# A change to a kernel

A Trainium2 kernel in raw Bass. Each change is traced through the code before it is run; then its result is given, and at the end why.

## The inputs

From the reference program:

~~~python
D_MODEL = 1024
BATCH = 1
SEQ = 512
DEPTH = 1
CTX_LEN = 256
GRID_W = 64
D_MIX = D_MODEL
D_ATTN = D_MIX // 2
D_CONV = D_MIX - D_ATTN
HEAD_DIM = 64
N_Q_HEADS = D_ATTN // HEAD_DIM
N_KV_HEADS = 2
GROUP = N_Q_HEADS // N_KV_HEADS
ROPE_AXIS_DIM = HEAD_DIM // 2
ROPE_THETA = 10000.0
Q_BLOCK = 128
CONV_WIDTH = 31
CONV_PAD = (CONV_WIDTH - 1) // 2
EPS = 1e-6
Q_LO, Q_HI = 0, D_ATTN
K_LO, K_HI = Q_HI, Q_HI + N_KV_HEADS * HEAD_DIM
V_LO, V_HI = K_HI, K_HI + N_KV_HEADS * HEAD_DIM
ZA_LO, ZA_HI = V_HI, V_HI + D_ATTN
GLU_LO, GLU_HI = ZA_HI, ZA_HI + 2 * D_CONV
ZC_LO, ZC_HI = GLU_HI, GLU_HI + D_CONV
D_IN = ZC_HI
DEPTH_2 = 2
BLOCK_Q = 128
LN_EPS = 1e-5
N_SB_HEADS = D_MODEL // (2 * HEAD_DIM)
N_DSA_HEADS = D_MODEL // (2 * HEAD_DIM)
N_IDX_HEADS = 4
IDX_DIM = 64
DSA_TOPK_MAX = 256
N_DIFF_HEADS = D_MODEL // (2 * HEAD_DIM)
DIFF_DIM = HEAD_DIM
D_FF = ((-(-8 * D_MODEL // 3)) + 255) // 256 * 256
SB_W = N_SB_HEADS * HEAD_DIM
DSA_W = N_DSA_HEADS * HEAD_DIM
def setup_inputs(seed=0):
    out = dict(first_inputs(seed))
    for name, value in second_inputs(seed + 1).items():
        if name != "x":
            out[name + "_2"] = value
    return out
def setup_inputs(seed=0):
    import zlib
    import numpy as np
    out = dict(_drawn_inputs(seed))
    spreads = {}
    factors = {'ctx': 3.462,
     'b_mod': 3.222,
     'norm_w': 3.027,
     'q_norm_w': 8.0,
     'k_norm_w': 8.0,
     'conv_b': 7.337,
     'conv_ln_w': 4.039,
     'conv_ln_b': 8.0,
     'b_pw': 6.151,
     'b_mod_2': 3.605,
     'lam_q1_2': 5.914,
     'lam_k1_2': 4.616,
     'lam_q2_2': 4.326,
     'lam_k2_2': 8.0,
     'subln_g_2': 23.225}
    for name, (base, spread) in spreads.items():
        noise = np.random.default_rng([zlib.crc32(name.encode()), seed]).standard_normal(out[name].shape)
        drawn = base * np.exp(spread * noise) if base else spread * noise
        out[name] = jnp.asarray(drawn.astype(out[name].dtype))
    for name, factor in factors.items():
        out[name] = (out[name] * factor).astype(out[name].dtype)
    return out
~~~

## The kernel

This version passes the check below. Parts that the changes do not touch are left out, as marked.

~~~python
from contextlib import ExitStack
import numpy as np
import concourse.bass as bass
from concourse import mybir
ALU = mybir.AluOpType
ACT = mybir.ActivationFunctionType
AX = mybir.AxisListType
F32 = mybir.dt.float32
F32R = mybir.dt.float32r
BF16 = mybir.dt.bfloat16
I32 = mybir.dt.int32
P = 128
SEQ, CTX, D = 512, 256, 1024
TT, CT, KT = SEQ // P, CTX // P, D // P
HD = 64
NH, NKV = 8, 2
# ... lines 17 to 56 left out
LAMBDA_INIT = 0.8 - 0.6 * float(np.exp(-0.3))
# ... lines 58 to 64 left out
QUERY_AT = {5: 0, 6: 1, 7: 2, 8: 3}
FIRST_GROUPS = (0, 2, 1, 3, 4, 5)
ODD_COLS = ((0, 1024), (2048,), (256, 1280), (512, 1536), (768, 1792), (2560,))
# ... lines 68 to 73 stand in the diff
def slot_of(step):
    at = BEFORE
    for i, (a, b) in enumerate(FILL):
        at += a + b
# ... lines 78 to 86 left out
COPY_SLOT = {4 * h + (3 if h < 4 else 4): h for h in range(7)}
# ... lines 88 to 90 left out
FACTOR_SLOT = {i + 3: h for i, h in COPY_SLOT.items()}
# ... lines 92 to 107 left out
def program(nc, t, out):
    ctx = ExitStack()
    with ctx:
        def sb(name, shape, dt=F32):
            return ctx.enter_context(nc.sbuf_tensor(name, shape, dt))
        def sem(name):
            return ctx.enter_context(nc.semaphore(name))
# ... lines 115 to 117 left out
        uH = sb("uH", [P, KT, SEQ], F32R)
        uL = sb("uL", [P, KT, SEQ], F32R)
# ... lines 120 to 144 left out
        acc, X, modp = ps[:, 0:4, :], ps[:, 4:7, :], ps[:, 7, :]
# ... lines 146 to 157 left out
        nmx = small[:, 120:152]
# ... lines 159 to 162 left out
        vec_in, x_in, ctx_in, tab_in, out_sem = sem("vec_in"), sem("x_in"), sem("ctx_in"), sem("tab_in"), sem("out_sem")
        w_landed = [sem("w_landed0"), sem("w_landed1")]
        m_landed = [sem("m_landed0"), sem("m_landed1")]
        m_first = [sem(f"m_first{i}") for i in range(4)]
        hi_done, lo_done, chunk_done = sem("hi_done"), sem("lo_done"), sem("chunk_done")
        acc_read = [sem("acc_read0"), sem("acc_read1")]
        consts, vecT, cols_rd, cpad_rd = sem("consts"), sem("vecT"), sem("cols_rd"), sem("cpad_rd")
        tick_done, mrow_rd, msum_rd, modT, mod_rd = sem("tick_done"), sem("mrow_rd"), sem("msum_rd"), sem("modT"), sem("mod_rd")
        ssq_rd, rin_rd, rstd_rd, xn_rd, sc_rd = sem("ssq_rd"), sem("rin_rd"), sem("rstd_rd"), sem("xn_rd"), sem("sc_rd")
        xjob, x_read = sem("xjob"), sem("x_read")
        u_tmp, u_hi, u_lo = sem("u_tmp"), sem("u_hi"), sem("u_lo")
        ctx_read, sq_rd, qv_rd, qrs_rd, rope_rd, rope_v = [sem(n) for n in (
            "ctx_read", "sq_rd", "qv_rd", "qrs_rd", "rope_rd", "rope_v")]
        qkT, qk_hi, qk_lo = sem("qkT"), sem("qk_hi"), sem("qk_lo")
        s_rd, mx_rd, p_rd, t_rd, pt_rd, pv_rd, o_rd = [sem(n) for n in ("s_rd", "mx_rd", "p_rd", "t_rd", "pt_rd", "pv_rd", "o_rd")]
        conv_rd, cmean, cd_rd, csq_rd, cvar, crs, ct_rd = [sem(n) for n in (
            "conv_rd", "cmean", "cd_rd", "csq_rd", "cvar", "crs", "ct_rd")]
        oT = sem("oT")
        ax_rd, ang_rd, sin_rd, odd_in = sem("ax_rd"), sem("ang_rd"), sem("sin_rd"), sem("odd_in")
        rp_rd, odd_rp, zero_rd, ixT, ix_hi, ix_lo, ixs_rd, ixr_rd, ix_acc, msk_rd = [sem(n) for n in (
            "rp_rd", "odd_rp", "zero_rd", "ixT", "ix_hi", "ix_lo", "ixs_rd", "ixr_rd", "ix_acc", "msk_rd")]
        jobT, job_hi, job_lo = sem("jobT"), sem("job_hi"), sem("job_lo")
        z_rd, zmin_rd, zexp_rd, zln_rd, sp_rd, arg_rd, wgt_rd, sv_rd, so_rd = [sem(n) for n in (
            "z_rd", "zmin_rd", "zexp_rd", "zln_rd", "sp_rd", "arg_rd", "wgt_rd", "sv_rd", "so_rd")]
        ds_rd, dmx_rd, dp_rd, dt_rd, dpv_rd, do_rd = [sem(n) for n in ("ds_rd", "dmx_rd", "dp_rd", "dt_rd", "dpv_rd", "do_rd")]
        dpt_rd = [sem("dpt_rd0"), sem("dpt_rd1")]
        aoT, ao_hi, ao_lo = sem("aoT"), sem("ao_hi"), sem("ao_lo")
        ln_mean, ln_d, ln_sq, ln_var, ln_rs, ln_t = [sem(n) for n in (
            "ln_mean", "ln_d", "ln_sq", "ln_var", "ln_rs", "ln_t")]
# ... lines 192 to 199 stand in the diff
        fpt_rd = [sem("fpt_rd0"), sem("fpt_rd1")]
        sln_sq, sln_v, sln_rs = sem("sln_sq"), sem("sln_v"), sem("sln_rs")
        xn_v, out_tile = sem("xn_v"), sem("out_tile")
        fin_T, fin_v, fin_in, fin_g = sem("fin_T"), sem("fin_v"), sem("fin_in"), sem("fin_g")
        fin_dg, fin_mh, fin_ml, fin_sum = sem("fin_dg"), sem("fin_mh"), sem("fin_ml"), sem("fin_sum")
        vch, ach, gch = sem("vector_chain"), sem("scalar_chain"), sem("gpsimd_chain")
# ... lines 206 to 211 left out
        xtok, ctok, xn = overlay([("xtok", [P, TT, D], F32), ("ctok", [P, CT, D], F32), ("xn", [P, TT, D], F32)])
# ... lines 213 to 258 left out
        otok, = overlay([("otok", [P, TT, D], F32)])
# ... lines 260 to 262 left out
        def s3(name, shape, dt=F32):
            return o2.enter_context(nc.sbuf_tensor(name, shape, dt))
        T1 = s3("T1", [P, TT, 3 * D])
        pdf = s3("pdf", [P, 2, 2, SEQ])
        pdT = s3("pdT", [P, 2, SEQ])
        qkH = s3("qkH", [P, 2, 2, SEQ], F32R)
        qkL = s3("qkL", [P, 2, 2, SEQ], F32R)
# ... lines 270 to 276 stand in the diff
        k_lo, v_hi, za, glu, zc = 512, 768, 768, 1280, 2304
        def cut(w, c0, n=WCOL):
            return w[:, c0:c0 + n].rearrange("(k p) n -> p k n", p=P)
        sources = []
# ... lines 281 to 329 left out
        def acc_tile(eng, a, m):
            counted = a // 2 + 1 - (1 if a > N_PW + 1 else 0)
            eng.wait_ge(acc_read[a % 2], 2 * counted - 1 + m)
# ... lines 333 to 339 left out
        def odd_out(eng, p, tts):
            for tt in tts:
                eng.wait_ge(acc_read[tt % 2], odd_base[tt % 2] + 2 * p + tt // 2 + 1)
        even_base = {(NC1 - d) % 2: acc_count(NC1 - d) for d in (1, 2)}
# ... lines 344 to 349 stand in the diff
            counted = a // 2 + 1 - (1 if a > N_PW + 1 else 0)
            eng.wait_ge(acc_read[a % 2], 2 * counted)
        def square(L, x):
            return sqd[:, x] if L % 2 else sqs[:, x]
# ... lines 354 to 368 left out
        biasB = last_raw[:, 0:D]
        gain_diag = last_raw[:, D:2 * D].rearrange("p (k n) -> p k n", k=KT)
        gain_rows = tmp[0:96, :, :].rearrange("p a n -> p (a n)")
        gain_split = uL[0:96, 0:2, :].rearrange("p a n -> p (a n)")
        mean_split = wlo[0:96, NCH % 2, 0:SEQ]
        sum_all, sq_all = spd[:, 2], spd[:, 3]
        last_sq, last_var, last_root = nmx[:, 0:4], nmx[:, 4:8], nmx[:, 8:12]
# ... lines 376 to 380 left out
        def _(sp):
            def load_chunk(n):
                if n >= 2:
                    sp.wait_ge(lo_done, n - 1)
                src = sources[n]
                if halved(n):
                    for c, part in src:
                        w = part.shape[2]
                        sp.dma_start(wide[0][n % 2][:, :, w * c:w * c + w], part).then_inc(w_landed[n % 2], 16)
                    return
                dst = wT4[0] if n in N_POINT else (wide[0] if N_PW <= n < NC1 else wT[0])
                sp.dma_start(dst[n % 2][:, 0:src.shape[1], 0:src.shape[2]], src).then_inc(w_landed[n % 2], 16)
            def load_tick(g, kp):
                k = 4 * g + kp
                ahead = 4 if g < 4 else 2
                if k >= 4 * G_POOL + 2:
                    sp.wait_ge(msum_rd, msum_after(k - 2))
                elif k >= 4 and k not in (16, 17):
                    sp.wait_ge(tick_done, k - ahead + 1)
                src = t["w_mod"][0] if g < 6 else t["w_mod_2"][(g - 6) // 12]
                c0 = GW * (FIRST_GROUPS[g] if g < 6 else (g - 6) % 12)
                sp.dma_start(tick_slot(k), src[256 * kp:256 * kp + 256, c0:c0 + GW]
                             .rearrange("(k p) n -> p k n", p=P)).then_inc(m_first[k % 4] if g < 4 else m_landed[k % 2], 16)
            row = lambda ap: ap.rearrange("(r f) -> r f", f=P)
            for r, ap in ((VC, t["c"][0]), (VCC, t["c_ctx"]), (VC2, t["c_2"][0]), (VBM, t["b_mod"][0]),
# ... lines 406 to 408 left out
                sp.dma_start(vr1[r:r + v.shape[0], 0], v).then_inc(vec_in, 16)
            sp.dma_start(vr1[0:NV2, 1], t["b_mod_2"].rearrange("l (r f) -> (l r) f", f=P)).then_inc(vec_in, 16)
            for r, name in ((0, "ln_mix_g_2"), (16, "ln_mix_b_2"), (32, "ln_ffn_g_2"), (48, "ln_ffn_b_2")):
                sp.dma_start(vr1[r:r + 16, 2], t[name].rearrange("l (r f) -> (l r) f", f=P)).then_inc(vec_in, 16)
            sp.dma_start(cwr[0:TAPS, :], t["conv_w"][0]).then_inc(vec_in, 16)
            for tt in range(TT):
                sp.dma_start(xtok[:, tt], t["x"][0, tt * P:tt * P + P, :]).then_inc(x_in, 16)
            for kp in range(4):
                load_tick(0, kp)
            sp.dma_start(ctok[:, :, :], t["ctx"][0].rearrange("(t p) n -> p t n", p=P)).then_inc(ctx_in, 16)
# ... lines 419 to 423 left out
            sp.dma_start(ropet[:, 0], t["cos1"].rearrange("(t p) n -> p t n", p=P)).then_inc(tab_in, 16)
            sp.dma_start(ropet[:, 1], t["sin1"].rearrange("(t p) n -> p t n", p=P)).then_inc(tab_in, 16)
            sp.dma_start(qkw[:, 0], t["q_norm_w"].to_broadcast([P, HD])).then_inc(tab_in, 16)
            for tt in range(TT):
                sp.dma_start(posi[:, tt:tt + 1], t["positions_2"][0, tt * P:tt * P + P]
                             .rearrange("(p o) -> p o", o=1)).then_inc(tab_in, 16)
            sp.dma_start(ifr[:, :], t["inv2"].to_broadcast([P, 32])).then_inc(tab_in, 16)
            sp.dma_start(qkw[:, 1], t["k_norm_w"].to_broadcast([P, HD])).then_inc(tab_in, 16)
# ... lines 432 to 436 left out
            def up_loads(l):
                def tick_load(i, kp):
                    sp.wait_ge(msum_rd, 11 * i + msum_after(4 * 19 + kp - 2))
                    sp.dma_start(mraw[:, kp % 2], t["w_mod_2"][1][256 * kp:256 * kp + 256, bass.ds(i * GW + GW, GW)]
                                 .rearrange("(k p) n -> p k n", p=P)).then_inc(m_landed[kp % 2], 16)
                with sp.Fori(0, 10) as i:
                    for e, w in ((0, "w_gate_2"), (1, "w_up_2")):
                        p = (N_UP[l] + e) % 2
                        sp.wait_ge(lo_done, 2 * i + (N_UP[l] + e + 1))
                        sp.dma_start(wT[0][p], t[w][l][:, bass.ds(i * WCOL + WCOL, WCOL)]
# ... lines 447 to 454 left out
                            load_tick(29, kp)
            up_loads(0)
            for n in range(N_DN[0], N_UP[1]):
# ... lines 458 to 464 stand in the diff
            for n in range(N_DN[1], NCH - 2):
                load_chunk(n + 2)
                if n == N_DN[1] + 3:
                    sp.wait_ge(mod_rd, 30)
                    sp.dma_start(biasB, t["ln_ffn_b_2"][1:2, :].to_broadcast([P, D])).then_inc(fin_in, 16)
                    sp.wait_ge(h_lo, 23)
                    sp.dma_start(gain_rows, t["ln_ffn_g_2"][1:2, :].to_broadcast([96, D])).then_inc(fin_in, 16)
            for i in range(2 * TT):
                tt, half = i % 4, i // 4
                sp.wait_ge(fin_v, i + 1)
                sp.dma_start(out[0, tt * P:tt * P + P, half * 512:half * 512 + 512],
                             otok[:, tt, half * 512:half * 512 + 512]).then_inc(out_sem, 16)
            sp.wait_ge(out_sem, 32 * TT)
        @block.gpsimd
        def _(pool):
            g = nc.gpsimd
            n = [0]
            def link(ins):
                n[0] += 1
                ins.then_inc(gch, 1)
                pool.wait_ge(gch, n[0])
# ... lines 486 to 488 left out
            g.memset(onesD[:], 1.0 / D)
# ... lines 490 to 500 left out
            def sum_tick(kp, slot, before, i=None):
# ... lines 502 to 504 left out
                g.tensor_tensor(w, w, cpad[:, 2 * kp:2 * kp + 2, 2:3].to_broadcast([P, 2, GW]), ALU.mult).then_inc(msum_rd, 1)
# ... lines 506 to 527 left out
            for i in range(8):
                w, sl, e = (uH, uL)[i // 2 % 2], i // 4, i % 2
# ... lines 530 to 555 left out
            def turn_pair(r):
                odd_out(pool, PAIR_PIECE[r], range(4))
                for tt in range(TT):
                    if tt in TURN_DVE[r]:
                        continue
                    v = T1[:, tt, D + 512 * (r % 2):D + 512 * (r % 2) + 512].rearrange("p (h z f) -> p h z f", z=2, f=32)
                    one, two = v[:, :, 0, :], v[:, :, 1, :]
                    tm = [got[:, i, :].rearrange("p (h f) -> p h f", f=32) for i in range(4)]
                    cs, sn = [ropet[:, i, tt:tt + 1].to_broadcast([P, 8, 32]) for i in range(2)]
# ... lines 565 to 568 left out
                    link(g.tensor_tensor(one, tm[0], tm[1], ALU.subtract))
                    g.tensor_tensor(two, tm[2], tm[3], ALU.add).then_inc(odd_rp, 1)
                    pool.wait_ge(odd_rp, 4 * r - sum(len(TURN_DVE[p]) for p in range(r)) + sum(u not in TURN_DVE[r] for u in range(tt + 1)))
            def scale_head(h):
                pool.wait_ge(ob_rd, h + 1)
# ... lines 574 to 583 stand in the diff
            scale_head(0)
            turn_pair(2)
# ... lines 586 to 593 stand in the diff
        def _(pe):
            mm, tr = nc.tensor.matmul, nc.tensor.transpose
            pe.wait_ge(vec_in, 16 * 15)
            pe.wait_ge(consts, 1)
# ... lines 598 to 633 left out
            def input_tile(f):
# ... lines 635 to 645 left out
                elif f >= 3:
# ... lines 647 to 753 left out
            for n in range(N_PW):
                turn = TURN_AT.get(n)
                if N_Q <= n <= N_KV:
# ... lines 757 to 762 left out
                    by_token(pair[n % 2], n, TT, uH, uL, turn=turn).then_inc(chunk_done, 1)
# ... lines 764 to 917 left out
            pe.wait_ge(ixq_rd, 1)
# ... lines 919 to 1004 left out
            for h in range(NH):
# ... lines 1006 to 1012 left out
                if h + 2 < NH:
# ... lines 1014 to 1021 left out
            def dsa_scores(i):
# ... lines 1023 to 1029 left out
                q_h, q_l = uH[:, sl, q * P:q * P + P], uL[:, sl, q * P:q * P + P]
                k_h, k_l = uH[:, 1 + h % 2, 0:w], uL[:, 1 + h % 2, 0:w]
# ... lines 1032 to 1052 left out
            pe.wait_ge(wgt_rd, NH - 1)
# ... lines 1054 to 1056 left out
            sb_values(NH - 1)
            pe.wait_ge(so_rd, NH)
# ... lines 1059 to 1067 left out
                    pe.wait_ge(job_lo, 10 + sum(at < i for at in DSA_JOB))
                    turn_group(DSA_TURN[i])
            dsa_values(NS - 1)
            def mixer_out(l, src):
# ... lines 1072 to 1081 stand in the diff
            def near_mean(L):
                pe.wait_ge(ln_pre, L + 1)
                mm(X[:, 0, :], onesD[:], spare(L, 3), start=True, stop=True).then_inc(ln_m4, 1)
            def moments(L, a):
# ... lines 1086 to 1129 left out
            def out_product(L, l, n0):
                for j in range(4):
                    n = n0 + j
                    turn = OUT_TURN.get(j) if l == 0 else None
                    product(n, use_of(n), KT, 8 * l if not j else None, uH, uL, wT[1], wT[2], turn, ready=ao_lo,
                            near=L if j == 2 else None, ends=L if j == 3 else None)
                moments(L, use_of(n0 + 3))
            pe.wait_ge(do_rd, NH)
# ... lines 1138 to 1188 left out
            def odd_half(n):
# ... lines 1190 to 1195 left out
                for k in range(4 if p == 0 else 0):
# ... lines 1197 to 1203 left out
                    for tt in range(TT):
                        xs = slice(tt * P, tt * P + P)
                        last = mm(acc[:, tt, :], uL[:, kk, xs], h_[:, k], start=False, stop=(kk == KT - 1))
                        if kk == KT - 1 and tt < 3:
                            last.then_inc(odd_tile, 1)
# ... lines 1209 to 1211 left out
                for s_ in range(16 if p else 0):
# ... lines 1213 to 1219 left out
                    if kk == KT - 1 and tt < 3:
                        last.then_inc(odd_tile, 1)
# ... lines 1222 to 1224 left out
            def diff_job(h, e, bank):
# ... lines 1226 to 1230 left out
                pe.wait_ge(odd_vrp, sum(len(TURN_DVE[i]) for i in range(r + 1)))
# ... lines 1232 to 1235 left out
            def diff_scores(i):
# ... lines 1237 to 1240 left out
                if i > TAIL:
                    pe.wait_ge(fp_rd, i - 1)
                elif i >= 1:
                    pe.wait_ge(fp_rd, i)
# ... lines 1245 to 1315 left out
        def _(act):
            A = nc.scalar.activation
            n_ = [0]
            def link(ins):
                n_[0] += 1
                ins.then_inc(ach, 1)
                act.wait_ge(ach, n_[0])
# ... lines 1323 to 1421 left out
            def move(i):
# ... lines 1423 to 1425 left out
                A(ptT[:, i % 2, :], X[:, 0:2, :].rearrange("p a n -> p (a n)")[:, 0:768], ACT.Copy).then_inc(pt_rd, 1)
# ... lines 1427 to 1444 left out
            A(utp[:, 0, 0:SEQ], acc[:, 3, :], ACT.Ln, scale=2.0, bias=eps1).then_inc(crs, 1)
            act.wait_ge(crs, 1)
            A(utp[:, 0, 0:SEQ], utp[:, 0, 0:SEQ], ACT.Exp, scale=-0.5).then_inc(crs, 1)
            high(U_AT + 2, uH[:, 2])
            high(U_AT + 3, uH[:, 3])
            for j in range(4):
# ... lines 1451 to 1453 left out
                A(tmp[:, i % 2], cy[:, j], ACT.Silu, bias=cols[:, VLB + j:VLB + j + 1],
                  scale=cols[:, VLW + j:VLW + j + 1]).then_inc(u_tmp, 1)
                high(i, yH[:, j])
            def turned(i):
                high(U_B2 + i, uH[:, i])
                A(xT[:, i], xT[:, i], ACT.Copy, scale=ALPHA).then_inc(ax_rd, 1)
# ... lines 1460 to 1476 left out
            def even_tile_out(p, tt):
                if tt < 3:
                    act.wait_ge(even_tile, 3 * p + tt + 1)
# ... lines 1480 to 1482 left out
                A(T0[:, tt, c0:c0 + w], acc[:, tt, 0:w], ACT.Copy).then_inc(acc_read[0], 1)
# ... lines 1484 to 1492 left out
            def index_highs():
                for j in range(3):
                    act.wait_ge(ixT, j + 1)
                    if j < 2:
                        A(ixH[:, j], X[:, j, :], ACT.Copy, scale=0.125).then_inc(ix_hi, 1)
                    else:
                        A(izH[0:HD, 0], X[0:HD, j, :], ACT.Copy)
                        A(izH[HD:P, 1], X[HD:P, j, :], ACT.Copy).then_inc(ix_hi, 1)
# ... lines 1501 to 1516 left out
            def job_high(j, sl, bank, keys):
                act.wait_ge(jobT, j + 1)
                if keys:
                    A(uH[0:HD, sl + 1], ps[0:HD, bank, :], ACT.Copy)
                    A(uH[HD:P, sl + 2], ps[HD:P, bank, :], ACT.Copy).then_inc(job_hi, 1)
                else:
                    A(uH[:, sl], ps[:, bank, :], ACT.Copy, scale=0.125).then_inc(job_hi, 1)
# ... lines 1524 to 1532 left out
            def sb_softplus(h):
# ... lines 1534 to 1539 left out
                A(w, w, ACT.Exp, scale=-1.0).then_inc(zexp_rd, 1)
# ... lines 1541 to 1551 left out
            for h in range(NH):
# ... lines 1553 to 1559 left out
                if h + 2 < NH:
# ... lines 1561 to 1569 left out
            def dsa_exps(i):
# ... lines 1571 to 1574 left out
                A(ptd[:, i % 2, 0:w], ps[:, 4 + i % 3, 0:w], ACT.Exp, bias=nmx[:, i:i + 1],
                  accum_out=rsum[:, i:i + 1]).then_inc(dp_rd, 1)
            def dsa_move(i):
# ... lines 1578 to 1581 left out
                A(ptdT[:, i % 2, 0:w], ps[:, i % 2, 0:w], ACT.Copy).then_inc(dpt_rd[i % 2], 1)
# ... lines 1583 to 1587 left out
                if i in DSA_JOB:
                    dsa_high(DSA_JOB[i])
                if i + 2 < NS:
                    dsa_exps(i + 2)
# ... lines 1592 to 1598 stand in the diff
                        act.wait_ge(ln_d, 4 * L + x + 1)
                    else:
                        acc_tile(act, a - (x < 6), x % 2)
                    A(square(L, x), xT[:, x], ACT.Square).then_inc(ln_sq, 1)
# ... lines 1603 to 1616 left out
            def norm(L, n):
# ... lines 1618 to 1621 left out
                A(rs, rs, ACT.Exp, scale=-0.5).then_inc(ln_rs, 1)
# ... lines 1623 to 1629 left out
                for x in range(8):
                    act.wait_ge(ln_t, 16 * L + x + 9)
                    A(xT[:, x], xT[:, x], ACT.Identity, bias=fcol[:, L, 3, x:x + 1],
                      scale=fcol[:, L, 2, x:x + 1]).then_inc(ax_rd, 1)
            def last_root_steps():
                act.wait_ge(ln_mean, 4)
                A(mean_split, X[0:96, 0, :], ACT.Copy, scale=-1.0 / 32).then_inc(fin_mh, 1)
# ... lines 1637 to 1641 left out
                A(last_root, last_root, ACT.Exp, scale=-0.5).then_inc(ln_rs, 1)
# ... lines 1643 to 1646 left out
            def feed_forward(l):
                n0, a0 = N_UP[l], use_of(N_UP[l])
                with act.Fori(0, 11) as i:
# ... lines 1650 to 1654 left out
                    A(whi[:, p, :], wraw[:, p, :], ACT.Copy).then_inc(hi_done, 1)
# ... lines 1656 to 1658 left out
                    A(whi[:, p, :], wraw[:, p, :], ACT.Copy).then_inc(hi_done, 1)
                    act.wait_ge(acc_read[(a0 + 1) % 2], 2 * i + acc_count(a0 + 1))
                    A(hH[:, :, :].rearrange("p k n -> p (k n)")[:, bass.ds(i * 1024, 1024)],
                      tmp[:, :, :].rearrange("p k n -> p (k n)"), ACT.Copy).then_inc(h_hi, 1)
                for n in range(N_DN[l], N_DN[l] + 12):
# ... lines 1664 to 1677 left out
                    if l and n == N_DN[l] + 8:
                        act.wait_ge(fin_in, 32)
                        A(gain_split, gain_rows, ACT.Copy).then_inc(fin_g, 1)
# ... lines 1681 to 1685 left out
            def odd_tile_out(p, tt):
                if tt < 3:
                    act.wait_ge(odd_tile, 3 * p + tt + 1)
                else:
                    act.wait_ge(chunk_done, N_ODD + 2 * p + 2)
                if p in PAIR_PIECE:
# ... lines 1692 to 1694 left out
                    c0 = D + 512 * (r % 2)
                else:
                    c0 = 2 * D + 512 * (p // 5)
                A(T1[:, tt, c0:c0 + 512], acc[:, tt, :], ACT.Copy).then_inc(acc_read[0], 1)
# ... lines 1699 to 1701 left out
            def diff_high(h, e, bank):
                if h >= 2:
                    act.wait_ge(fs_rd, 4 * h - 4)
                act.wait_ge(jobT, 13 + 2 * h + e + 1)
                A(qkH[:, h % 2, e], ps[:, bank, :], ACT.Copy, scale=1.0 if e else 0.125).then_inc(job_hi, 1)
            def diff_exps(i):
                w = (ROWS[i % 4] + 1) * P
                act.wait_ge(fmx_rd, i + 1)
                if i >= 2:
                    act.wait_ge(ft_rd, i - 1)
                for c in range(2):
                    A(pdf[:, i % 2, c, 0:w], ps[:, s_bank(i) + c, 0:w], ACT.Exp, bias=fmx[:, 2 * (i % 4) + c:2 * (i % 4) + c + 1],
                      accum_out=rsum[:, i - i % 4 + ROWS[i % 4]:i - i % 4 + ROWS[i % 4] + 1] if c == 0 else fsum[:, i % 4:i % 4 + 1]).then_inc(fp2_rd if c == 0 else fp_rd, 1)
            def diff_move(i):
                w = (ROWS[i % 4] + 1) * P
                act.wait_ge(ft_rd, i + 1)
                if i >= 2:
                    act.wait_ge(fpv_rd, i - 1)
                A(pdT[:, i % 2, 0:w], ps[:, p_bank(i), 0:w], ACT.Copy).then_inc(fpt_rd[i % 2], 1)
# ... lines 1721 to 1727 stand in the diff
                if h >= 1:
                    act.wait_ge(osum_rd, h)
                A(osq[:, :], outb[:, h % 2, :], ACT.Square).then_inc(osq_rd, 1)
            def diff_root(h):
                ms = nmx[:, 4 * h:4 * h + 4]
                act.wait_ge(sln_sq, h + 1)
                A(ms, ms, ACT.Ln, scale=1.0 / P, bias=eps2).then_inc(sln_v, 1)
                act.wait_ge(sln_v, h + 1)
                A(ms, ms, ACT.Exp, scale=-0.5).then_inc(sln_rs, 1)
# ... lines 1737 to 1740 left out
            act.wait_ge(lam_rd, 1)
            nc.scalar.preload_act_table_set(LOG_EXP)
            A(lam[:, 0:2], lam[:, 0:2], ACT.Exp).then_inc(lam_rd, 1)
# ... lines 1744 to 1771 left out
            diff_copy(NH - 1)
            diff_square(NH - 1)
            mixer_high(1, range(3))
            mixer_high(1, range(3, 5))
            diff_root(NH - 1)
# ... lines 1777 to 1782 left out
        def _(dve):
            V = nc.vector
            n_ = [0]
            def link(ins):
                n_[0] += 1
                ins.then_inc(vch, 1)
                dve.wait_ge(vch, n_[0])
            def split_low(n):
                dve.wait_ge(hi_done, n + 1)
                V.tensor_tensor(wlo[:, n % 2, :], wraw[:, n % 2, :], whi[:, n % 2, :].bitcast(F32),
                                ALU.subtract).then_inc(lo_done, 1)
            def group_columns(g):
                dve.wait_ge(modT, g + 1)
                if g < 6:
# ... lines 1797 to 1799 left out
                    V.tensor_tensor(o, src, b.unsqueeze(2).to_broadcast([P, 4, 2]), ALU.add).then_inc(mod_rd, 1)
# ... lines 1801 to 1804 left out
            def low(i, dst, hi):
                dve.wait_ge(u_hi, i + 1)
                V.tensor_tensor(dst, tmp[:, i % 2, 0:dst.shape[-1]], hi.bitcast(F32), ALU.subtract).then_inc(u_lo, 1)
# ... lines 1808 to 1871 left out
            def query_low(j):
                dve.wait_ge(qk_hi, j + 3)
                V.tensor_tensor(qL[:, j], oTp[j], qH[:, j].bitcast(F32), ALU.subtract).then_inc(qk_lo, 1)
# ... lines 1875 to 2180 left out
            def index_lows():
                for j in range(3):
                    dve.wait_ge(ix_hi, j + 1)
                    if j < 2:
                        V.scalar_tensor_tensor(ixL[:, j], X[:, j, :], 0.125, ixH[:, j].bitcast(F32),
                                               ALU.mult, ALU.subtract).then_inc(ix_lo, 1)
                    else:
                        V.tensor_tensor(izL[0:HD, 0], X[0:HD, j, :], izH[0:HD, 0].bitcast(F32), ALU.subtract)
                        V.tensor_tensor(izL[HD:P, 1], X[HD:P, j, :], izH[HD:P, 1].bitcast(F32),
                                        ALU.subtract).then_inc(ix_lo, 1)
# ... lines 2191 to 2250 left out
            def job_low(j, sl, bank, keys):
                dve.wait_ge(job_hi, j + 1)
                if keys:
                    V.tensor_tensor(uL[0:HD, sl + 1], ps[0:HD, bank, :], uH[0:HD, sl + 1].bitcast(F32), ALU.subtract)
                    V.tensor_tensor(uL[HD:P, sl + 2], ps[HD:P, bank, :], uH[HD:P, sl + 2].bitcast(F32),
                                    ALU.subtract).then_inc(job_lo, 1)
                else:
                    V.scalar_tensor_tensor(uL[:, sl], ps[:, bank, :], 0.125, uH[:, sl].bitcast(F32),
                                           ALU.mult, ALU.subtract).then_inc(job_lo, 1)
# ... lines 2260 to 2281 left out
            for h in range(NH):
                steps = range(TOPK_SB[h], TOPK_SB[h + 1])
                if h + 1 < NH:
# ... lines 2285 to 2306 left out
            def dsa_max(i):
                w = (i % 4 + 1) * P
                dve.wait_ge(ds_rd, i + 1)
                V.tensor_reduce(nmx[:, i:i + 1], ps[:, 4 + i % 3, 0:w], AX.X, ALU.max, negate=True).then_inc(dmx_rd, 1)
# ... lines 2311 to 2316 left out
            def dsa_out(h):
                dve.wait_ge(dpv_rd, 4 * h + 4)
                link(V.reciprocal(rinv[:, 4 * h:4 * h + 4], rsum[:, 4 * h:4 * h + 4]))
                V.tensor_tensor(T0[:, :, 512 + h * HD:512 + h * HD + HD],
                                ps[:, 2 + 5 * (h % 2), 0:256].rearrange("p (t d) -> p t d", t=4),
                                rinv[:, 4 * h:4 * h + 4].unsqueeze(2).to_broadcast([P, 4, HD]), ALU.mult).then_inc(do_rd, 1)
            dsa_max(0)
            dsa_max(1)
            sb_out(NH - 1)
# ... lines 2326 to 2340 left out
                if i >= 25:
                    sum_step(17, i - 25)
            sum_step(17, 7)
            dsa_out(NH - 1)
# ... lines 2345 to 2351 stand in the diff
                bias = cols[:, (VLMB, VLFB)[L % 2] + 8 * l:(VLMB, VLFB)[L % 2] + 8 * l + 8]
                f = [fcol[:, L, i] for i in range(4)]
                if L < 3:
                    sc_, sh = (mod(l, 4), mod(l, 3)) if L % 2 == 0 else (mod(1, 1), mod(1, 0))
# ... lines 2356 to 2404 left out
            def norm(L, n):
                sq, var, R = spare(L, 3), spare(L, 2), X[:, 2, :]
                def centred(x):
                    V.tensor_tensor(xT[:, x], xT[:, x], X[:, 0, :], ALU.subtract).then_inc(ln_t, 1)
                def low_part(x):
                    i = U_LN[L] + x
                    dve.wait_ge(u_hi, i + 1)
                    V.scalar_tensor_tensor(uL[:, x], tmp[:, i % 2], fcol[:, L, 1, x:x + 1], uH[:, x].bitcast(F32),
                                           ALU.add, ALU.subtract).then_inc(u_lo, 1)
                dve.wait_ge(ln_row, L + 1)
                dve.wait_ge(ln_var, L + 1)
                V.tensor_tensor(var, X[:, 1, :], sq, ALU.subtract).then_inc(ln_v, 1)
# ... lines 2417 to 2434 left out
            def last_norm():
# ... lines 2436 to 2442 left out
                V.scalar_tensor_tensor(mean_split[64:96], X[64:96, 0, :], -1.0 / 32, mean_split[64:96].bitcast(F32),
                                       ALU.mult, ALU.subtract).then_inc(fin_ml, 1)
                dve.wait_ge(ln_row, 4)
                V.tensor_tensor(last_var, X[:, 1, 0:4], last_sq, ALU.subtract).then_inc(ln_v, 1)
# ... lines 2447 to 2455 left out
            def feed_forward(l):
# ... lines 2457 to 2461 left out
                with dve.Fori(0, 11) as i:
# ... lines 2463 to 2468 left out
                    V.tensor_tensor(wlo[:, p, :], wraw[:, p, :], whi[:, p, :].bitcast(F32), ALU.subtract).then_inc(lo_done, 1)
# ... lines 2470 to 2475 left out
                    V.tensor_tensor(wlo[:, p, :], wraw[:, p, :], whi[:, p, :].bitcast(F32), ALU.subtract).then_inc(lo_done, 1)
                    dve.wait_ge(h_hi, i + (11 * l + 1))
                    fl = [w[:, :, :].rearrange("p k n -> p (k n)")[:, bass.ds(i * 1024, 1024)] for w in (hL, hH)]
                    V.tensor_tensor(fl[0], tmp[:, :, :].rearrange("p k n -> p (k n)"), fl[1].bitcast(F32),
                                    ALU.subtract).then_inc(h_lo, 1)
# ... lines 2481 to 2487 left out
                for j in range(4):
                    for c in range(3):
# ... lines 2490 to 2504 left out
                        if l and j == 3 and c == 0:
                            dve.wait_ge(fin_g, 1)
                            V.tensor_tensor(gain_split[32:64], gain_rows[32:64], gain_split[32:64].bitcast(F32), ALU.subtract)
# ... lines 2508 to 2514 left out
            def odd_tile_out(p, tt):
                if tt < 3:
                    dve.wait_ge(odd_tile, 3 * p + tt + 1)
                else:
                    dve.wait_ge(chunk_done, N_ODD + 2 * p + 2)
                if p in PAIR_PIECE:
# ... lines 2521 to 2523 left out
                    c0 = D + 512 * (r % 2)
                else:
                    c0 = 2 * D + 512 * (p // 5)
                V.tensor_copy(T1[:, tt, c0:c0 + 512], acc[:, tt, :]).then_inc(acc_read[1], 1)
            def odd_low(e, half):
                n = N_ODD + e + 2
                c = slice(1024 * half, 1024 * half + 1024)
                if half == 0:
                    dve.wait_ge(hi_done, n + 1)
                    V.tensor_tensor(wlo[:, n % 2, c], wraw[:, n % 2, c], whi[:, n % 2, c].bitcast(F32), ALU.subtract)
                else:
                    V.tensor_tensor(wlo[:, n % 2, c], wraw[:, n % 2, c], whi[:, n % 2, c].bitcast(F32),
                                    ALU.subtract).then_inc(lo_done, 1)
            def turn_pair(r, tt):
                odd_out(dve, PAIR_PIECE[r], (tt,))
                v = T1[:, tt, D + 512 * (r % 2):D + 512 * (r % 2) + 512].rearrange("p (h z f) -> p h z f", z=2, f=32)
                one, two = v[:, :, 0, :], v[:, :, 1, :]
                tm = [tmp[:, i // 2, 256 * (i % 2):256 * (i % 2) + 256].rearrange("p (h f) -> p h f", f=32) for i in range(4)]
                cs, sn = [ropet[:, i, tt:tt + 1].to_broadcast([P, 8, 32]) for i in range(2)]
# ... lines 2543 to 2546 left out
                V.tensor_tensor(one, tm[0], tm[1], ALU.subtract)
                V.tensor_tensor(two, tm[2], tm[3], ALU.add).then_inc(odd_vrp, 1)
                dve.wait_ge(odd_vrp, 1 + sum(len(TURN_DVE[p]) for p in range(r)) + TURN_DVE[r].index(tt))
            def diff_low(h, e, bank):
                dve.wait_ge(job_hi, 13 + 2 * h + e + 1)
                if e:
                    V.tensor_tensor(qkL[:, h % 2, e], ps[:, bank, :], qkH[:, h % 2, e].bitcast(F32),
                                    ALU.subtract).then_inc(job_lo, 1)
                else:
                    V.scalar_tensor_tensor(qkL[:, h % 2, e], ps[:, bank, :], 0.125, qkH[:, h % 2, e].bitcast(F32),
                                           ALU.mult, ALU.subtract).then_inc(job_lo, 1)
            def diff_max(i):
                w = (ROWS[i % 4] + 1) * P
                dve.wait_ge(fs_rd, i + 1)
                if i >= 4:
                    dve.wait_ge(fp_rd, i - 3)
                V.tensor_reduce(fmx[:, 2 * (i % 4):2 * (i % 4) + 2], ps[:, s_bank(i):s_bank(i) + 2, 0:w], AX.X, ALU.max,
                                negate=True).then_inc(fmx_rd, 1)
            def diff_combine(i):
                w = (ROWS[i % 4] + 1) * P
                f = finv[:, i % 4:i % 4 + 1]
                dve.wait_ge(fp_rd, i + 1)
# ... lines 2569 to 2573 left out
                V.scalar_tensor_tensor(p0, p1, f, p0, ALU.mult, ALU.add).then_inc(fa_rd, 1)
            def head_mean(h):
                ms = nmx[:, 4 * h:4 * h + 4]
                V.reciprocal(rinv[:, 4 * h:4 * h + 4], rsum[:, 4 * h:4 * h + 4]).then_inc(dinv_rd, 1)
                dve.wait_ge(osq_rd, h + 1)
                V.tensor_reduce(ms, osq[:, :].rearrange("p (t n) -> p t n", t=TT), AX.X, ALU.add).then_inc(osum_rd, 1)
                dve.wait_ge(osum_rd, h + 1)
                dve.wait_ge(dinv_rd, h + 1)
                link(V.tensor_tensor(ms, ms, rinv[:, 4 * h:4 * h + 4], ALU.mult))
                V.tensor_tensor(ms, ms, rinv[:, 4 * h:4 * h + 4], ALU.mult).then_inc(sln_sq, 1)
            def head_factor(h):
# ... lines 2585 to 2595 stand in the diff
            split_low(N_ODD + 3)
            turn_pair(0, 2)
            turn_pair(0, 3)
            dve.wait_ge(lam_rd, 2)
            link(V.tensor_tensor(lam[:, 2:3], lam[:, 1:2], lam[:, 0:1], ALU.subtract))
            link(V.tensor_scalar(lam[:, 3:4], lam[:, 2:3], -LAMBDA_INIT, None, ALU.add))
# ... lines 2602 to 2609 left out
            for i in range(NS):
# ... lines 2611 to 2629 left out
                    odd_low(LOW_SLOT[i], 1)
                if i in MEAN_SLOT:
                    head_mean(MEAN_SLOT[i])
                if i in TURN_SLOT:
# ... lines 2634 to 2649 stand in the diff
            norm(2, N_UP[1] + 1)
            feed_forward(1)
_INS = ["x", "c", "ctx", "c_ctx", "w_mod", "b_mod", "norm_w", "w_in", "q_norm_w", "k_norm_w", "conv_w", "conv_b",
        "conv_ln_w", "conv_ln_b", "w_pw", "b_pw", "w_out", "c_2", "positions_2", "w_mod_2", "b_mod_2",
        "w_in_even_2", "w_out_even_2", "w_in_odd_2", "lam_q1_2", "lam_k1_2", "lam_q2_2", "lam_k2_2", "subln_g_2",
# ... lines 2655 to 2663 left out
def kernel(**inputs):
# ... lines 2665 to 2675 left out
    out = nc.dram_tensor("out_0_dram", (1, SEQ, D), _mybir.dt.float32, kind="ExternalOutput").ap()
# ... lines 2677 to 2679 left out
~~~

## The check

Each version is built for the chip and then run in the instruction-level simulator with its race detector on. The run must end, and the outputs must be finite and agree with the reference within bounds. A version can fail by a data race, a semaphore race, a deadlock, NaN or inf, wrong values, a read of memory that it has not written, or a refusal by the build. The simulator fills memory that was never written with NaN and refuses most reads of bytes that still belong to an earlier tile.

## Change 1, to the kernel above

~~~diff
--- before.py
+++ after.py
@@ -68,6 +68,7 @@
 PAIR_PIECE = (0, 2, 3, 4)
 TURN_DVE = ((2, 3), (2, 3), (3,), (3,))
 TAIL = 17
+POOL_HEADS = 4
 FILL = ((6, 6), (6, 6), (4, 4)) + 10 * ((3, 4),) + 3 * ((4, 4),) + ((2, 0),) + 15 * ((0, 0),)
 BEFORE = 64
 assert BEFORE + sum(a + b for a, b in FILL) == 192
@@ -192,8 +193,8 @@
         ln_pre, ln_m4, ln_sh, ln_pair, ln_six, ln_row, ln_v, half_done = [sem(n) for n in (
             "ln_pre", "ln_m4", "ln_sh", "ln_pair", "ln_six", "ln_row", "ln_v", "half_done")]
         h_hi, h_lo = sem("h_hi"), sem("h_lo")
-        lam_rd, fs_rd, fmx_rd, fp_rd, fa_rd, ft_rd, fpv_rd, fo_rd, fo_half = [sem(n) for n in (
-            "lam_rd", "fs_rd", "fmx_rd", "fp_rd", "fa_rd", "ft_rd", "fpv_rd", "fo_rd", "fo_half")]
+        lam_rd, fs_rd, fmx_rd, fp_rd, fa_rd, ft_rd, fpv_rd, fo_rd, subg_rd = [sem(n) for n in (
+            "lam_rd", "fs_rd", "fmx_rd", "fp_rd", "fa_rd", "ft_rd", "fpv_rd", "fo_rd", "subg_rd")]
         odd_tile, odd_vrp, ob_rd, osq_rd, osum_rd, fac_rd, fo_last, even_tile, ixq_rd = [sem(n) for n in (
             "odd_tile", "odd_vrp", "ob_rd", "osq_rd", "osum_rd", "fac_rd", "fo_last", "even_tile", "ixq_rd")]
         dq_rd, dinv_rd, fp2_rd, wsc_rd = sem("dq_rd"), sem("dinv_rd"), sem("fp2_rd"), sem("wsc_rd")
@@ -270,7 +271,7 @@
         got = s3("got", [P, 4, 256])
         outb = s3("outb", [P, 2, 512])
         osq = s3("osq", [P, 512])
-        subg = s3("subg", [P, P])
+        subg = s3("subg", [P, 1])
         lv = s3("lv", [P, 4, HD])
         o2.close()
         w_in, w_out, w_pw = t["w_in"][0], t["w_out"][0], t["w_pw"][0]
@@ -344,6 +345,11 @@
         def even_out(eng, p, tts):
             for tt in tts:
                 eng.wait_ge(acc_read[tt % 2], even_base[tt % 2] + 2 * p + tt // 2 + 1)
+        def head_scaled(eng, h):
+            if h < POOL_HEADS:
+                eng.wait_ge(fo_rd, h + 1)
+            else:
+                eng.wait_ge(fo_last, h + 1 - POOL_HEADS)
         def slot_full(eng, n):
             eng.wait_ge(w_landed[n % 2], landed(n))
         def acc_gone(eng, a):
@@ -458,7 +464,7 @@
                 load_chunk(n + 2)
                 if n == N_ODD:
                     sp.wait_ge(chunk_done, N_ODD)
-                    sp.dma_start(subg[:, :], t["subln_g_2"].to_broadcast([P, P])).then_inc(odd_in, 16)
+                    sp.dma_start(subg[:, :], t["subln_g_2"][0].rearrange("(p o) -> p o", o=1)).then_inc(odd_in, 16)
                     for k, name in enumerate(("lam_q1_2", "lam_k1_2", "lam_q2_2", "lam_k2_2")):
                         sp.dma_start(lv[:, k], t[name].to_broadcast([P, HD])).then_inc(odd_in, 16)
             up_loads(1)
@@ -574,10 +580,7 @@
                 pool.wait_ge(fac_rd, h + 1)
                 o = outb[:, h % 2, :].rearrange("p (t n) -> p t n", t=TT)
                 f = nmx[:, 4 * h:4 * h + 4].unsqueeze(2).to_broadcast([P, TT, P])
-                g.tensor_tensor(o, o, f, ALU.mult).then_inc(fo_half, 1)
-                pool.wait_ge(fo_half, h + 1)
-                g.tensor_tensor(T1[:, :, h * P:h * P + P], o, subg[:, :].unsqueeze(1).to_broadcast([P, TT, P]),
-                                ALU.mult).then_inc(fo_rd, 1)
+                g.tensor_tensor(T1[:, :, h * P:h * P + P], o, f, ALU.mult).then_inc(fo_rd, 1)
             far_half(1, A_DN[0] + 3)
             turn_pair(0)
             turn_pair(1)
@@ -586,8 +589,7 @@
             scale_head(1)
             scale_head(2)
             turn_pair(3)
-            for h in range(3, NH - 1):
-                scale_head(h)
+            scale_head(3)
             far_half(2, use_of(N_ODD + 15))
             far_half(3, A_DN[1] + 3)
         @block.tensor
@@ -1072,10 +1074,8 @@
                 for k in range(KT):
                     if k >= 3:
                         pe.wait_ge(ao_lo, 8 * l + k - 2)
-                    if l and k < KT - 1:
-                        pe.wait_ge(fo_rd, k + 1)
-                    elif l:
-                        pe.wait_ge(fo_last, 1)
+                    if l:
+                        head_scaled(pe, k)
                     for tt in range(TT):
                         last = tr(X[:, k % 3, tt * P:tt * P + P], src[:, tt, k * P:k * P + P], ident[:])
                     last.then_inc(aoT, 1)
@@ -1592,7 +1592,11 @@
             def mixer_high(l, ks=range(KT)):
                 for k in ks:
                     act.wait_ge(aoT, 8 * l + k + 1)
-                    A(uH[:, k], X[:, k % 3, :], ACT.Copy).then_inc(ao_hi, 1)
+                    if l:
+                        act.wait_ge(subg_rd, 1)
+                        A(uH[:, k], X[:, k % 3, :], ACT.Copy, scale=subg[:, 0:1]).then_inc(ao_hi, 1)
+                    else:
+                        A(uH[:, k], X[:, k % 3, :], ACT.Copy).then_inc(ao_hi, 1)
             def squares(L, a, xs):
                 for x in xs:
                     if x < 4:
@@ -1721,7 +1725,7 @@
             def diff_copy(h):
                 act.wait_ge(fpv_rd, 4 * h + 4)
                 if h >= 2:
-                    act.wait_ge(fo_rd, h - 1)
+                    head_scaled(act, h - 2)
                 A(outb[:, h % 2, :], ps[:, 7, :], ACT.Copy).then_inc(ob_rd, 1)
             def diff_square(h):
                 act.wait_ge(ob_rd, h + 1)
@@ -2345,7 +2349,12 @@
             def mixer_low(l, ks=range(KT)):
                 for k in ks:
                     dve.wait_ge(ao_hi, 8 * l + k + 1)
-                    V.tensor_tensor(uL[:, k], X[:, k % 3, :], uH[:, k].bitcast(F32), ALU.subtract).then_inc(ao_lo, 1)
+                    if l:
+                        dve.wait_ge(subg_rd, 1)
+                        V.scalar_tensor_tensor(uL[:, k], X[:, k % 3, :], subg[:, 0:1], uH[:, k].bitcast(F32),
+                                               ALU.mult, ALU.subtract).then_inc(ao_lo, 1)
+                    else:
+                        V.tensor_tensor(uL[:, k], X[:, k % 3, :], uH[:, k].bitcast(F32), ALU.subtract).then_inc(ao_lo, 1)
             def fold(L):
                 l = L // 2
                 gain = cols[:, (VLMG, VLFG)[L % 2] + 8 * l:(VLMG, VLFG)[L % 2] + 8 * l + 8]
@@ -2585,11 +2594,16 @@
                 ms = nmx[:, 4 * h:4 * h + 4]
                 dve.wait_ge(sln_rs, h + 1)
                 V.tensor_tensor(ms, ms, rinv[:, 4 * h:4 * h + 4], ALU.mult).then_inc(fac_rd, 1)
+            def head_scale(h):
+                o = outb[:, h % 2, :].rearrange("p (t n) -> p t n", t=TT)
+                f = nmx[:, 4 * h:4 * h + 4].unsqueeze(2).to_broadcast([P, TT, P])
+                dve.wait_ge(fac_rd, h + 1)
+                V.tensor_tensor(T1[:, :, h * P:h * P + P], o, f, ALU.mult).then_inc(fo_last, 1)
             dve.wait_ge(odd_in, 80)
             pr = lv[:, 0:4:2, :]
             link(V.tensor_tensor(pr, pr, lv[:, 1:4:2, :], ALU.mult))
             V.tensor_reduce(lam[:, 0:2], pr, AX.X, ALU.add).then_inc(lam_rd, 1)
-            link(V.tensor_scalar(subg[:, :], subg[:, :], 1.0 - LAMBDA_INIT, None, ALU.mult))
+            V.tensor_scalar(subg[:, :], subg[:, :], 1.0 - LAMBDA_INIT, None, ALU.mult).then_inc(subg_rd, 1)
             split_low(N_ODD + 2)
             odd_tile_out(0, 1)
             odd_tile_out(0, 3)
@@ -2634,16 +2648,13 @@
                     turn_pair(*TURN_SLOT[i])
                 if i in FACTOR_SLOT:
                     head_factor(FACTOR_SLOT[i])
+                    if FACTOR_SLOT[i] >= POOL_HEADS:
+                        head_scale(FACTOR_SLOT[i])
             mixer_low(1, range(2))
             head_mean(NH - 1)
             mixer_low(1, range(2, 5))
             head_factor(NH - 1)
-            o = outb[:, 1, :].rearrange("p (t n) -> p t n", t=TT)
-            f = nmx[:, 4 * NH - 4:4 * NH].unsqueeze(2).to_broadcast([P, TT, P])
-            dve.wait_ge(fac_rd, NH)
-            link(V.tensor_tensor(o, o, f, ALU.mult))
-            V.tensor_tensor(T1[:, :, D - P:D], o, subg[:, :].unsqueeze(1).to_broadcast([P, TT, P]),
-                            ALU.mult).then_inc(fo_last, 1)
+            head_scale(NH - 1)
             mixer_low(1, range(5, 8))
             split_low(N_ODD + 13)
             out_steps(2, 1, N_ODD + 12)
~~~

### Trace

1. Hunks in order.
 - `POOL_HEADS = 4` is added.
 - Semaphore `fo_half` becomes `subg_rd`.
 - `subg` shrinks from `[P, P]` to `[P, 1]`.
 - `head_scaled(eng, h)` is new: `fo_rd` for h < 4, `fo_last` otherwise.
 - The DMA of `subln_g_2` becomes one value per partition, still on `odd_in`.
 - `scale_head` on Pool becomes one multiply from `outb` into `T1`.
 - Pool runs heads 0 to 3 only.
 - `mixer_out` on PE waits with `head_scaled`.
 - `mixer_high` and `mixer_low` multiply by `subg[:, 0:1]` when `l` is 1.
 - `diff_copy` waits with `head_scaled(act, h - 2)`.
 - DVE gains `head_scale`. The `subg` scaling loses its `link` and increments `subg_rd`.
 - The slot loop calls `head_scale` for h >= 4, and the tail calls it for head 7.

2. Is the gain still applied to the right index? Before, `subg[:, :].unsqueeze(1)` multiplied column n of each 128-wide head by gain n, tokens on partitions. Now `mixer_out` transposes `src[:, tt, k * P:k * P + P]` into `X[:, k % 3, ...]`, so partition p of `X` is column k*128+p, feature p of head k. `subg[p, 0]` is gain p from `t["subln_g_2"][0].rearrange("(p o) -> p o", o=1)`. The old `to_broadcast([P, P])` and the surrounding `[1, 128]` style fit `[0]` yielding 128 values; the declaration itself is left out. The factor `1.0 - LAMBDA_INIT` is applied once to `subg`. All eight heads share one gain, so k = 0, 4 and 7 get the same product as before.

3. The high and low split: ACT writes g*X rounded into `uH`; DVE writes `X*g - uH`, with `ALU.mult, ALU.subtract` in the right order. Layer 0 takes the old branches. The sum of the parts is g*X to about fp32 rounding, the same scheme as `diff_low` with 0.125.

4. Operand legality. ACT takes `scale=subg[:, 0:1]`, a `[128, 1]` SBUF pointer; the Trainium skill says scale may be a per-partition pointer with the data in PSUM or SBUF. The function is Copy, and the printed pointer scales are on Identity and Silu; a pointer scale on Copy is not printed. The skill mentions special operand handling for Copy but no ban on a pointer scale, so a small doubt remains. The DVE form has one PSUM tensor, one SBUF tensor and an SBUF pointer, so the limit of one PSUM tensor input holds. `head_scale` has two SBUF inputs, both starting at partition 0, so no quadrant hang.

5. Who writes `subg` before its reads? SP counts five increments: one `subg` plus four `lv`, 5*16 = 80, matching `dve.wait_ge(odd_in, 80)`. The in-place `tensor_scalar` follows that wait and increments `subg_rd` to 1. ACT and DVE both wait `subg_rd` 1 before their reads. Did the removed `link` protect something else? DVE's next reads of `lam` wait `lam_rd` 2, and the `link` on `pr` precedes the reduce. The counter in `link` and its wait move together, so skipping one call leaves no missing `vch` value.

6. Smaller `subg` moves `lv` down by up to 508 bytes. Could `lv` land on bytes still used by an earlier tenant? Those bytes belonged to the old `subg` or `lv`, both first written after `sp.wait_ge(chunk_done, N_ODD)`. Both DMAs still follow that wait, so the new footprint is a subset guarded identically.

7. Slots by hand. `COPY_SLOT` is `4 * h + (3 if h < 4 else 4)`: heads 0 to 6 at 3, 7, 11, 15, 20, 24, 28. `FACTOR_SLOT` adds 3: 6, 10, 14, 18, 23, 27, 31. With 32 steps (four per head) DVE calls `head_scale` at 23, 27 and 31 for heads 4, 5 and 6, then head 7 in the tail. `fo_last` therefore goes 1, 2, 3, 4; only DVE increments it, in order. `fo_rd` goes 1 to 4 from Pool alone.

8. The waits. `diff_copy(2)` asks `fo_rd` 1, `diff_copy(5)` asks `fo_rd` 4, `diff_copy(6)` asks `fo_last` 1, `diff_copy(7)` asks `fo_last` 2. PE at k = 0 asks `fo_rd` 1, at k = 3 asks 4, at k = 4 asks `fo_last` 1, at k = 7 asks 4. Every target is reached exactly. A left-out wait on `fo_rd` above 4 would hang; none is printed, and both printed consumers were converted.

9. Does a circle form? ACT's copy of head 6 at slot 28 needs DVE slot 23, which needs `sln_rs` 5 from ACT's root for head 4; the old `head_factor(4)` already needed that root in the same slot. Copy 7 needs slot 27. In the tail DVE runs `mixer_low` 0 and 1, the mean, `mixer_low` 2 to 4, factor 7, `head_scale(7)`. ACT runs `diff_copy(7)`, `diff_square(7)`, `mixer_high` 0 to 4, `diff_root(7)`. PE up to k = 4 needs only `fo_last` 1, and k = 7 needs 4, set before DVE reaches `mixer_low` 5. No circle closes.

10. Is `head_scale` ordered behind the ACT write of `outb` without `ob_rd`? `head_mean(h)` on DVE waits `osq_rd` h+1; ACT increments it with `diff_square(h)`, issued after ACT's own `act.wait_ge(ob_rd, h + 1)`. The chain reaches DVE. `nmx` is written by `head_factor`, and `head_scale` waits `fac_rd` h+1, meeting the skill's warning that DVE issue order alone does not make a same-engine read safe.

11. Slot reuse in `outb`: copy 6 overwrites slot 0 after `fo_last` 1, the completed read of head 4; copy 7 does likewise with head 5. Heads 2 and 3 are covered by `fo_rd` 3 and 4. Pool no longer writes `outb` in place, so losing `fo_half` loses no dependency; its next `turn_pair` touches `got` and columns from `D` up, disjoint from 0 to 1023.

12. `T1` columns 512 to 1023 are now written by DVE. Printed `T1` writes of pieces start at `D`, so nothing else is hit. `far_half(2, ...)` on Pool may now start before heads 4 to 6 finish; its body is left out, so its own waits cannot be confirmed, though its argument names a tile use.

13. Weighing: index, counts, reuse and order all close on printed lines. The riskiest access is DVE's read of `outb` in `head_scale`, closed by `dve.wait_ge(osq_rd, h + 1)` and `dve.wait_ge(fac_rd, h + 1)`. Doubts left are the Copy with a pointer scale and the unseen `far_half`. The forecast is a pass.

Verdict before the run: it passes the check (chance of passing: 86 in 100).

### Result

The version passed the check. It also gave the right result on a Trainium2 chip.

## Why change 1 passed

A near version failed with a semaphore race:

~~~text
SemaphoreRace: Activation (I-9228) waits for semaphore $221 fo_rd >= 4, which can be met by Pool (I-810) (incremented it to 4) and also by DVE (I-11877) (incremented it to 5): on hardware the wait may pass after either.
~~~

From that version to this one (the hunks that bear on the fault; 3 others are left out):

~~~diff
--- before.py
+++ after.py
@@ -345,4 +346,9 @@
             for tt in tts:
                 eng.wait_ge(acc_read[tt % 2], even_base[tt % 2] + 2 * p + tt // 2 + 1)
+        def head_scaled(eng, h):
+            if h < POOL_HEADS:
+                eng.wait_ge(fo_rd, h + 1)
+            else:
+                eng.wait_ge(fo_last, h + 1 - POOL_HEADS)
         def slot_full(eng, n):
             eng.wait_ge(w_landed[n % 2], landed(n))
@@ -1070,5 +1076,5 @@
                         pe.wait_ge(ao_lo, 8 * l + k - 2)
                     if l:
-                        pe.wait_ge(fo_rd, k + 1)
+                        head_scaled(pe, k)
                     for tt in range(TT):
                         last = tr(X[:, k % 3, tt * P:tt * P + P], src[:, tt, k * P:k * P + P], ident[:])
@@ -1720,5 +1726,5 @@
                 act.wait_ge(fpv_rd, 4 * h + 4)
                 if h >= 2:
-                    act.wait_ge(fo_rd, h - 1)
+                    head_scaled(act, h - 2)
                 A(outb[:, h % 2, :], ps[:, 7, :], ACT.Copy).then_inc(ob_rd, 1)
             def diff_square(h):
@@ -2593,5 +2599,5 @@
                 f = nmx[:, 4 * h:4 * h + 4].unsqueeze(2).to_broadcast([P, TT, P])
                 dve.wait_ge(fac_rd, h + 1)
-                V.tensor_tensor(T1[:, :, h * P:h * P + P], o, f, ALU.mult).then_inc(fo_rd, 1)
+                V.tensor_tensor(T1[:, :, h * P:h * P + P], o, f, ALU.mult).then_inc(fo_last, 1)
             dve.wait_ge(odd_in, 80)
             pr = lv[:, 0:4:2, :]
~~~

The riskiest part of the change is moving heads 4 to 6 of one job, scaling the heads, from Pool to DVE. Pool scales heads 0 to 3 and DVE scales heads 4 to 7, while ACT and PE wait for the results. The version holds because each engine counts on its own semaphore: Pool's multiply ends in `.then_inc(fo_rd, 1)`, DVE's `head_scale` in `.then_inc(fo_last, 1)`, and `head_scaled` picks `fo_rd` for `h < POOL_HEADS` and `fo_last` with `h + 1 - POOL_HEADS` otherwise.

The near version let `head_scale` increment `fo_rd` too. Its message names ACT I-9228 waiting for `fo_rd >= 4`, which Pool I-810 meets by raising it to 4 and DVE I-11877 by raising it to 5. The wait is likely `act.wait_ge(fo_rd, h - 1)` in `diff_copy(5)`: head 3 must be scaled before `outb[:, 1, :]` is overwritten. Nothing that the checker accepted placed DVE's head 4 increment after that wait or after Pool's head 3 increment, so a count of 4 did not prove that Pool had finished head 3. The rule behind the message: a wait is refused when an increment that it did not count can also meet it and is ordered neither after the wait nor after the increments that it counted. With the split, `fo_rd` ends at 4 from Pool and `fo_last` at 4 from DVE.

The trace in hindsight. The forecast was right. Steps 7 and 8 decided it: `fo_last` goes 1 to 4 from DVE, `fo_rd` 1 to 4 from Pool, and each target belongs to one engine. The recounted factor slots 6, 10, 14, 18, 23, 27, 31 agree.

The pass settles, for the simulator, the doubt in step 4 about Copy with a pointer scale and the one in step 12 about `far_half`; the right result on the chip supports both there.

Steps resting on unseen text: 2 on the declared shape of `subln_g_2`, 7 on 32 steps for `NS`, 8 on no other `fo_rd` wait being left out, 9 partly on ACT's slot order, 12 on `far_half`.

To carry over. When a sequence of jobs counted by one semaphore is split between two engines, check that each engine's increments go to their own semaphore, unless those that a wait does not count are ordered after it or after the increments that it counts, and that every consumer, the buffer-reuse waits included, picks the semaphore and the count of the engine that did that job.
